# A change to a kernel

A Trainium2 kernel in raw Bass. Each change is traced through the code before it is run; then its result is given, and at the end why.

## The inputs

From the reference program:

~~~python
D_MODEL = 1024
BATCH = 1
SEQ = 512
DEPTH = 1
DEC_BATCH = 1
DEC_SEQ = 64
PAST_LEN = 512
CHUNK = 64
WINDOW = 128
WIN_CHUNKS = WINDOW // CHUNK
ATTN_HEADS = 8
ATTN_KV_HEADS = 2
ATTN_GROUP = ATTN_HEADS // ATTN_KV_HEADS
ATTN_HEAD_DIM = 64
RET_HEADS = 4
RET_KEY_DIM = 128
RET_VALUE_DIM = 256
RET_ROPE_BASE = 10000.0
FFN_HIDDEN = ((8 * D_MODEL + 3 * 256 - 1) // (3 * 256)) * 256
PLE_DIM = 256
NORM_EPS = 1e-6
GN_EPS = 1e-5
IN_SIZES = (ATTN_HEADS * ATTN_HEAD_DIM, ATTN_KV_HEADS * ATTN_HEAD_DIM, ATTN_KV_HEADS * ATTN_HEAD_DIM,
            RET_HEADS * RET_KEY_DIM, RET_HEADS * RET_KEY_DIM, RET_HEADS * RET_VALUE_DIM,
            RET_HEADS * RET_VALUE_DIM, D_MODEL, D_MODEL)
D_IN = sum(IN_SIZES)
kernel_name = 'swa_sink_retention_hybrid_stream_step'
_drawn_inputs = setup_inputs
def setup_inputs(seed: int = 0) -> dict:
    key = jax.random.key(seed)
    ks = jax.random.split(key, 24)
    f32 = jnp.float32
    n_win = min(WINDOW, PAST_LEN)
    def nrm(k, shape, scale):
        return jax.random.normal(k, shape, f32) * scale
    def gain(k):
        return 1.0 + nrm(k, (DEPTH, D_MODEL), 0.01)
    return {
        'x_prompt': nrm(ks[0], (BATCH, SEQ, D_MODEL), 1.0),
        'x_sample': nrm(ks[1], (DEC_BATCH, DEC_SEQ, D_MODEL), 1.0),
        'p_prompt': nrm(ks[2], (DEPTH, BATCH, SEQ, PLE_DIM), 1.0),
        'p_sample': nrm(ks[3], (DEPTH, DEC_BATCH, DEC_SEQ, PLE_DIM), 1.0),
        'cache_attn_k': nrm(ks[4], (DEPTH, DEC_BATCH, n_win, ATTN_KV_HEADS, ATTN_HEAD_DIM), 1.0),
        'cache_attn_v': nrm(ks[5], (DEPTH, DEC_BATCH, n_win, ATTN_KV_HEADS, ATTN_HEAD_DIM), 1.0),
        'state_ret': nrm(ks[6], (DEPTH, DEC_BATCH, RET_HEADS, RET_KEY_DIM, RET_VALUE_DIM), 0.5),
        'g_mix_pre': gain(ks[7]),
        'w_in': nrm(ks[8], (DEPTH, D_MODEL, D_IN), D_MODEL ** -0.5),
        'attn_sinks': nrm(ks[9], (DEPTH, ATTN_HEADS), 1.0),
        'w_branch_attn': nrm(ks[10], (DEPTH, ATTN_HEADS * ATTN_HEAD_DIM, D_MODEL), (ATTN_HEADS * ATTN_HEAD_DIM) ** -0.5),
        'w_branch_ret': nrm(ks[11], (DEPTH, RET_HEADS * RET_VALUE_DIM, D_MODEL), (RET_HEADS * RET_VALUE_DIM) ** -0.5),
        'w_out': nrm(ks[12], (DEPTH, D_MODEL, D_MODEL), D_MODEL ** -0.5),
        'g_mix_post': gain(ks[13]),
        'g_ffn_pre': gain(ks[14]),
        'w_ffn_gate': nrm(ks[15], (DEPTH, D_MODEL, FFN_HIDDEN), D_MODEL ** -0.5),
        'w_ffn_up': nrm(ks[16], (DEPTH, D_MODEL, FFN_HIDDEN), D_MODEL ** -0.5),
        'w_ffn_down': nrm(ks[17], (DEPTH, FFN_HIDDEN, D_MODEL), FFN_HIDDEN ** -0.5),
        'g_ffn_post': gain(ks[18]),
        'w_ple_proj': nrm(ks[19], (DEPTH, PLE_DIM, D_MODEL), PLE_DIM ** -0.5),
        'w_ple_gate': nrm(ks[20], (DEPTH, D_MODEL, D_MODEL), D_MODEL ** -0.5),
    }
def setup_inputs(seed=0):
    import zlib
    import numpy as np
    out = dict(_drawn_inputs(seed))
    spreads = {}
    factors = {'g_mix_pre': 3.462,
     'attn_sinks': 8.0,
     'g_mix_post': 6.909,
     'g_ffn_pre': 7.156,
     'g_ffn_post': 8.0}
    for name, (base, spread) in spreads.items():
        noise = np.random.default_rng([zlib.crc32(name.encode()), seed]).standard_normal(out[name].shape)
        drawn = base * np.exp(spread * noise) if base else spread * noise
        out[name] = __import__('jax').numpy.asarray(drawn.astype(out[name].dtype))
    for name, factor in factors.items():
        out[name] = (out[name] * factor).astype(out[name].dtype)
    return out
~~~

## The kernel

This version passes the check below. Parts that the changes do not touch are left out, as marked.

~~~python
from contextlib import ExitStack
import numpy as np
import concourse.bass as bass
from concourse import mybir
F32 = mybir.dt.float32
F32R = mybir.dt.float32r
ALU = mybir.AluOpType
ACT = mybir.ActivationFunctionType
P = 128
D = 1024
SEQ, DEC = 512, 64
ROWS = SEQ + DEC
# ... lines 13 to 17 left out
GROUP = HEADS // KV
# ... lines 19 to 54 left out
T_ALL = T_ROT + 2 * ROWS
MASKED = -1.0e30
def tables():
    t = np.zeros((P, T_ALL), np.float32)
    t[:, T_ID:T_ID + P] = np.eye(P)
    m = np.arange(P, dtype=np.float64)
    for h in range(RH):
        lg = np.log1p(-np.exp2(-5.0 - h))
        diff = m[None, :] - m[:, None]
        t[:, T_DEC + h * P:T_DEC + (h + 1) * P] = np.where(
            diff >= 0, np.exp(lg * np.maximum(diff, 0)), 0.0) * RK ** -0.5
        t[:, T_QD + h * P:T_QD + (h + 1) * P] = np.exp(lg * (m + 1))[None, :]
        t[:, T_KD + h] = np.exp(lg * (P - 1 - m)) * RK ** -0.5
        t[:, T_KDS + h] = np.where(m < DEC, np.exp(lg * np.maximum(DEC - 1 - m, 0)), 0.0) * RK ** -0.5
        t[:, T_GL + h] = np.exp(lg * P)
        t[:, T_GLS + h] = np.exp(lg * DEC)
    k = np.arange(KW)[None, :]
    late = np.arange(P)[:, None] >= 64
    own = np.where(late, k >= 64, k < 192)
    t[:, T_MASK:T_MASK + KW] = np.where(own & (k >= P), 0.0, MASKED)
    t[:, T_MASK + KW:T_MASK + 2 * KW] = np.where(own, 0.0, MASKED)
    t[:, T_MASK + 2 * KW:T_MASK + 3 * KW] = np.where(k < P + DEC, 0.0, MASKED)
    half = RK // 2
    inv = (1.0 / (np.float32(10000.0) ** np.linspace(0.0, 1.0, half, dtype=np.float32))).astype(np.float32)
    ang = (np.arange(ROWS, dtype=np.float32)[None, :] * inv[:, None]).astype(np.float32)
    cos, sin = np.cos(ang.astype(np.float64)), np.sin(ang.astype(np.float64))
    t[:, T_ROT:T_ROT + ROWS] = np.concatenate([cos, cos])
    t[:, T_ROT + ROWS:T_ALL] = np.concatenate([-sin, sin])
    return t
def unit(base, step=0, i=0):
    return base // 2 + (step // 2) * i, base % 2
def span(start, size):
    return slice(start, start + size) if isinstance(start, int) else bass.ds(start, size)
def wait(eng, sem, value):
    if not (isinstance(value, int) and value <= 0):
        eng.wait_ge(sem, value)
PLACES = [
    [("att", "A", 0), ("ret", "A", 0)],
    [("att", "N", 0)],
    [("ret", "B", 0), ("ret", "A", 1), ("ret", "N", 0)],
    [("att", "B", 0), ("ret", "C", 0)],
    [("att", "C", 0), ("ret", "B", 1), ("ret", "A", 2), ("ret", "N", 1)],
    [("ret", "C", 1), ("att", "A", 1)],
    [("ret", "B", 2), ("ret", "A", 3), ("ret", "N", 2)],
    [("ret", "C", 2), ("att", "N", 1)],
    [("att", "B", 1), ("ret", "B", 3), ("ret", "A", 4), ("ret", "N", 3)],
    [("ret", "C", 3), ("att", "C", 1)],
    [("ret", "B", 4), ("ret", "N", 4), ("v", None, 0)],
    [("ret", "C", 4), ("v", None, 1)],
]
BRANCH_TILES = (0, 5, 10, GROUP + KD)
def earlier_use(c):
    return 1 if c == 0 else 2
def block_size(b):
    if isinstance(b, int) and b == 0:
        return P, P, KW, {1: P}
    if isinstance(b, int) and b == RH:
# ... lines 112 to 118 stand in the diff
PLE_FIRST = 6
FFN_BANK = {(0, 0): 0, (1, 0): 1, (2, 0): 2, (3, 0): 3, (0, 1): 4, (1, 1): 5, (2, 1): 0, (3, 1): 1,
            (4, 0): 2, (4, 1): 3, (5, 0): 4, (5, 1): 5}
PA0, PS1, PS2, PA1, PS4, PS3, PB1 = range(PRODUCTS)
def group_of(i):
    return next(g for g, tiles in enumerate(GROUPS) if i in tiles)
def down_tiles(n):
    return len(GROUPS[n // KD])
def event_order():
    def both(kind, cs):
        return [(kind, c, h) for c in cs for h in range(2)]
    def split(kind, cs):
        return [(kind, c, h) for h in range(2) for c in cs]
    order = both("out", range(4)) + split("out", range(4, KD)) + both("ple", range(PLE_FIRST))
    order += [("ffn", n, 0) for n in range(4)] + both("ple", range(PLE_FIRST, KD))
    order += [("ffn", n, 1) for n in range(4)] + both("ffn", range(4, 2 * PLAIN))
    for g, tiles in enumerate(GROUPS):
        order += [("prod", i, t) for i in tiles if i >= PLAIN for t in range(PRODUCTS)]
        c0 = KD * g
        order += both("down", range(c0, c0 + KD)) if g < 2 else \
            both("down", range(c0, c0 + 4)) + split("down", range(c0 + 4, c0 + KD))
    return order + split("gate", range(4)) + both("gate", range(4, KD - 1)) + [("gate", KD - 1, 1), ("gate", KD - 1, 0)]
def use_order():
    order = [("out", c) for c in range(KD)] + [("ffn", n) for n in range(2 * PLAIN)]
    for g, tiles in enumerate(GROUPS):
        order += [("prod", i, t) for i in tiles if i >= PLAIN for t in range(PRODUCTS)]
        order += [("down", KD * g + c) for c in range(KD)]
    return order + [("gate", c) for c in range(KD)]
EVENTS = event_order()
EVENT = {e: n + 1 for n, e in enumerate(EVENTS)}
def last_event(u):
    return EVENT[u] if u[0] == "prod" else EVENT[u + (1,)]
def weight_places():
    quarter, made, freed = {}, {}, {}
    reader = [0] * 8
    q = 0
    for n, u in enumerate(use_order()):
        made[u] = U_OUT + n + 1
        if u[0] == "gate":
            if u[1] >= 4:
                before = ("down", 2 * KD + u[1])
                quarter[u], freed[u] = quarter[before], last_event(before)
            continue
        size = 1 if u[0] == "prod" else 2
        q += q % size
        quarter[u] = q % 8
        freed[u] = max(reader[(q + i) % 8] for i in range(size))
        for i in range(size):
            reader[(q + i) % 8] = last_event(u)
        q += size
    return quarter, made, freed
QUARTER, MADE, FREED = weight_places()
def raw_places():
    place, count, freed = {}, {}, {}
    used = [U_OUT - 1, U_OUT, 0, 0]
    loads = [U_OUT // 2, U_OUT // 2, 0, 0]
    r = 0
    for u in use_order():
        if u[0] == "prod" and u[2] > 1 or u[0] == "gate" and u[1] >= 4:
# ... lines 178 to 181 left out
        used[s] = MADE[("prod", u[1], PRODUCTS - 1)] if u[0] == "prod" else MADE[u]
# ... lines 183 to 185 left out
def bank_turns():
# ... lines 187 to 189 left out
    for e in EVENTS:
        if e[0] == "prod":
            b = e[2]
        else:
# ... lines 194 to 197 left out
            if e[0] == "ffn":
# ... lines 199 to 212 left out
S_STEP = {PS1: 0, PS2: 1, PS4: 2, PS3: 3}
def encoder_layer(nc, x_p, x_s, p_p, p_s, cache_k, cache_v, state_in, g_mix_pre, w_in, sinks_in,
                  w_ba, w_br, w_out, g_mix_post, g_ffn_pre, w_fg, w_fu, w_fd, g_ffn_post, w_pp, w_pg,
                  table_in, scratch, y_p, y_s, k_p, v_p, r_p, k_s, v_s, r_s):
    with ExitStack() as ctx:
        base = (nc.sbuf_base + 63) // 64 * 64
        cursor = [base]
        def place(name, shape, dt=F32, at=None):
            size = int(np.prod(shape[1:])) * 4
# ... lines 222 to 305 left out
        yh = place("yh", [P, KD, ROWS], F32R, at=c_at)
        ml = place("ml", [P, KD, ROWS], F32R, at=e_at)
        yl = place("yl", [P, KD, ROWS], F32R, at=d_at)
# ... lines 309 to 316 left out
        t_low_part = place("t_low_part", [P, 2, KD // 2, HALF], at=fh_at + PLAIN * ROWS * 4)
        t_high_part = place("t_high_part", [P, 2, KD // 2, HALF], at=fl_at + PLAIN * ROWS * 4)
# ... lines 319 to 401 left out
        t_ready, t_hi, t_lo, s_ready = sem("t_ready"), sem("t_hi"), sem("t_lo"), sem("s_ready")
        gate_ready, u3_ready, f_ready, f_hi, f_lo = (
            sem("gate_ready"), sem("u3_ready"), sem("f_ready"), sem("f_hi"), sem("f_lo"))
# ... lines 405 to 452 left out
        def _(sp):
# ... lines 454 to 518 left out
            for n in range(2 * PLAIN):
                load_two(("ffn", n), (wfg_v, wfu_v)[n % 2], P * (n // 2))
            for g, tiles in enumerate(GROUPS):
                for i in tiles:
                    if i >= PLAIN:
                        load_two(("prod", i, 0), wfg_v, P * i)
                        load_two(("prod", i, 1), wfu_v, P * i)
# ... lines 526 to 548 left out
        def _(pe):
# ... lines 550 to 773 left out
            def weight(u, k):
# ... lines 775 to 778 left out
                hi, lo = (whi, wlo) if s < 2 else (whi2, wlo2)
                return hi[:, s % 2, at:at + P], lo[:, s % 2, at:at + P]
# ... lines 781 to 785 left out
            def open_bank(e):
# ... lines 787 to 789 left out
                elif b == PB1:
# ... lines 791 to 796 left out
            def half_unit(kind, c, h, x_h, x_l, ks=KD, ready=None, hooks={}):
                e = (kind, c, h)
                pe.wait_ge(lo_ready, MADE[(kind, c)])
                open_bank(e)
                for k in range(ks):
                    if ready is not None:
                        ready(k)
                    ins = triple(e, weight((kind, c), k), x_h[:, k, cols(h)], x_l[:, k, cols(h)], k == 0, k == ks - 1)
                    if k == ks - 1:
                        done(ins, e)
                    if k in hooks:
                        hooks[k]()
# ... lines 809 to 812 left out
                    for c, h in jobs:
                        e = (kind, c, h)
                        if k == 0:
                            pe.wait_ge(lo_ready, MADE[(kind, c)])
                            open_bank(e)
                        ins = triple(e, weight((kind, c), k), x_h[:, k, cols(h)], x_l[:, k, cols(h)], k == 0, k == ks - 1)
                        if k == ks - 1:
                            done(ins, e)
                    if k in hooks:
                        hooks[k]()
            def half_sums_of(h, ready):
                pe.wait_ge(*ready)
                for i in range(HT):
                    at = h * HALF + i * HP
                    ins = nc.tensor.matmul(side[h][0:HP, HALF + i:HALF + i + 1], sqacc[:, at:at + HP], ones[:, 0:1],
                                           start=True, stop=True)
                ins.then_inc(half_sums[h], 1)
            def half_factor(h, n):
                pe.wait_ge(half_rstd[h], n + 1)
                for i in range(HT):
                    ins = nc.tensor.matmul(side[h][:, i * HP:(i + 1) * HP],
                                           rstd[0:HP, HT * h + i:HT * h + i + 1].to_broadcast([HP, P]),
                                           ident[0:HP, 0:HP], start=True, stop=True)
                ins.then_inc(half_bcast[h], 1)
            several("out", ((0, 0), (0, 1)), yh, ml, ready=lambda k: pe.wait_ge(m_lo, k + 1))
            for c in range(1, 4):
                for h in range(2):
                    half_unit("out", c, h, yh, ml)
            for c in range(4, KD):
                half_unit("out", c, 0, yh, ml)
            pe.wait_ge(ret_gated, 5 * RH + CREDIT)
            pe.wait_ge(ret_norm, 5 * RH + CREDIT)
            pe.wait_ge(ret_state, 5 * RH + CREDIT)
            half_unit("out", 4, 1, yh, ml, hooks={4: lambda: half_sums_of(0, (sq_added, 10))})
            half_unit("out", 5, 1, yh, ml, hooks={1: lambda: half_factor(0, 0)})
            half_unit("out", 6, 1, yh, ml)
            half_unit("out", 7, 1, yh, ml)
            pe.wait_ge(ple_lo, KP)
            pe.wait_ge(pl_ready, KP)
            behind = {(1, 1): lambda: half_sums_of(0, (sqr_added, 7)), (2, 1): lambda: half_sums_of(1, (sq_added, 14)),
                      (3, 0): lambda: half_factor(0, 1), (4, 1): lambda: half_factor(1, 0),
                      (6, 0): lambda: half_factor(1, 1)}
            def ple_units(cs):
                for c in cs:
                    for h in range(2):
                        e = ("ple", c, h)
                        open_bank(e)
                        for k in range(KP):
                            at = slice(c * P, (c + 1) * P)
                            ins = triple(e, (whi_p[:, k, at], wlo_p[:, k, at]), ph[:, k, cols(h)], pl[:, k, cols(h)],
                                         k == 0, k == KP - 1)
                        done(ins, e)
                        if (c, h) in behind:
                            behind[(c, h)]()
            ple_units(range(PLE_FIRST))
            several("ffn", [(n, 0) for n in range(4)], yh, yl, ready=lambda k: pe.wait_ge(y_lo, k + 1),
                    hooks={6: lambda: half_sums_of(1, (sqr_added, 14))})
# ... lines 870 to 878 stand in the diff
                       PS4: (yh[:, upper, r1], yl[:, upper, r1]), PS1: (th[:, 0], tl[:, 0]),
                       PS2: (th[:, 1], tl[:, 1]), PS3: (th[:, 2], tl[:, 2]), PB1: (th[:, 3], tl[:, 3])}
            def product(i, t):
                e = ("prod", i, t)
                pe.wait_ge(lo_ready, MADE[e])
                if i == PLAIN and t in (PS1, PS2, PS3, PB1):
                    pe.wait_ge(t_lo, (PS1, PS2, PS3, PB1).index(t) + 1)
                open_bank(e)
                x_h, x_l = factors[t]
                for k in range(KD // 2):
# ... lines 889 to 895 stand in the diff
                        for t in range(PRODUCTS):
                            product(i, t)
                c0, ks = KD * g, len(tiles)
                several("down", ((c0, 0), (c0, 1)), fh, fl, ks, ready=lambda k: f_wait(tiles[k]))
                for c in range(c0 + 1, c0 + (KD if g < 2 else 4)):
                    for h in range(2):
                        half_unit("down", c, h, fh, fl, ks)
            for c in range(c0 + 4, c0 + KD):
                half_unit("down", c, 0, fh, fl, ks)
            half_unit("down", c0 + 4, 1, fh, fl, ks, hooks={4: lambda: half_sums_of(0, (sq_added, 24))})
            half_unit("down", c0 + 5, 1, fh, fl, ks, hooks={1: lambda: half_factor(0, 2)})
            half_unit("down", c0 + 6, 1, fh, fl, ks)
            half_unit("down", c0 + 7, 1, fh, fl, ks)
            def y_transposes(n):
                pe.wait_ge(y_ready, n + 1)
                wait(pe, y_rows, n - 1)
                for i in range(HT):
                    ins = nc.tensor.transpose(side[n % 2][0:HP, i * P:(i + 1) * P],
                                              yt[:, n % 2, i * HP:(i + 1) * HP], ident)
                ins.then_inc(y_t, 1)
            several("gate", ((0, 0), (1, 0)), yh, yl, ready=lambda k: pe.wait_ge(y_lo, 2 * KD + k + 1),
                    hooks={5: lambda: half_sums_of(1, (sq_added, 28))})
            several("gate", ((2, 0), (3, 0)), yh, yl, hooks={0: lambda: half_factor(1, 2)})
            several("gate", ((0, 1), (1, 1)), yh, yl, ready=lambda k: pe.wait_ge(y_lo, 3 * KD + k + 1))
            several("gate", ((2, 1), (3, 1)), yh, yl, hooks={1: lambda: y_transposes(0), 3: lambda: y_transposes(1),
                                                             5: lambda: y_transposes(2), 7: lambda: y_transposes(3)})
            half_unit("gate", 4, 0, yh, yl, hooks={1: lambda: y_transposes(4), 4: lambda: y_transposes(5)})
            half_unit("gate", 4, 1, yh, yl, hooks={1: lambda: y_transposes(6), 3: lambda: y_transposes(7),
                                                   5: lambda: y_transposes(8)})
            for n in range(10, 2 * KD):
                half_unit(*Y_ORDER[n], yh, yl, hooks={4: lambda: y_transposes(n - 1)})
            y_transposes(2 * KD - 1)
            assert seen[0] == len(EVENTS)
        @block.scalar
        def _(act):
            def split_hi(vs, n=KD * P):
                v, s = vs
                act.wait_ge(loaded[s], 32 * (v + 1))
                wait(act, unit_done, 2 * v + s - 1)
                nc.scalar.activation(whi[:, s, 0:n], raw[:, s, 0:n], ACT.Copy).then_inc(hi_ready, 1)
            def settled():
                act.sem_inc(act_passed, 1)
            act.dma_start(ident, table_in[:, T_ID:T_ID + P]).then_inc(ident_in, 16)
            act.dma_start(g_row[0:KD, :], g_mix_pre[0].rearrange("(k p) -> k p", p=P)).then_inc(gain_in, 16)
            for s_ in (state_p_out, state_s_out):
                act.sem_inc(s_, 16 * CREDIT)
            def row_squares(r):
                size = P if r < RT - 1 else DEC
                for q in range(QUARTERS):
                    act.wait_ge(x_in[q], 32)
                wait(act, squares_ready, r)
                nc.scalar.activation(square[0:size, :], x_row[0:size, r, :], ACT.Square,
                                     accum_out=rowsum[0:size, r:r + 1]).then_inc(squares_ready, 1)
            act.wait_ge(init_done, 1)
            nc.scalar.activation(preload[:, :], zeros[:, 0:1], ACT.Copy)
            act.wait_ge(gain_ready, 1)
            for k in range(KD):
# ... lines 953 to 1074 left out
            def merged(c):
                act.wait_ge(m_ready, c + 1)
                settled()
                nc.scalar.activation(yh[:, span(c, 1), :].rearrange("p a n -> p (a n)"), ta[:, :], ACT.Copy).then_inc(m_hi, 1)
# ... lines 1079 to 1092 left out
            def gate_operand(c):
                if c < 2:
                    act.wait_ge(lo_ready, MADE[("prod", FT - 1, PB1)])
                elif c < 4:
                    act.wait_ge(f_lo, PLAIN + FT)
# ... lines 1098 to 1102 left out
            def hi(u):
                if u in (("out", 0), ("out", 1)):
                    act.wait_ge(unit_done, U_OUT - 1 + u[1])
                elif u in (("out", 2), ("out", 3)):
                    act.wait_ge(unit_done, U_OUT)
                elif FREED[u] > 0:
                    act.wait_ge(pe_done, FREED[u])
                q = QUARTER[u]
                dst = hi_of(q)
                if u[0] != "prod":
                    n = (down_tiles(u[1]) if u[0] == "down" else KD) * P
                    act.wait_ge(loaded[RAW[u]], LOADS[u])
                    nc.scalar.activation(dst[:, 0:n], raw_of(RAW[u])[:, 0:n], ACT.Copy).then_inc(hi_ready, 1)
                elif u[2] in (PA0, PA1, PB1):
                    part = ("prod", u[1], 1 if u[2] == PB1 else 0)
                    act.wait_ge(loaded[RAW[part]], LOADS[part])
                    at = 0 if u[2] == PA0 else QUART
                    nc.scalar.activation(dst[:, 0:QUART], raw_of(RAW[part])[:, at:at + QUART], ACT.Copy).then_inc(hi_ready, 1)
                else:
                    act.wait_ge(s_ready, 4 * (u[1] - PLAIN) + S_STEP[u[2]] + 1)
                    nc.scalar.activation(dst[:, 0:QUART], s_sum[:, S_STEP[u[2]], :], ACT.Copy).then_inc(hi_ready, 1)
            hi(("out", 0))
            hi(("out", 1))
            merged(7)
            hi(("out", 2))
            hi(("out", 3))
# ... lines 1129 to 1139 left out
            for c in range(4):
                out_tile(c, 0)
                out_tile(c, 1)
                hi(("out", c + 4))
                if c == 1:
                    act.wait_ge(ple_in, 32)
                    for k in range(KP):
                        nc.scalar.activation(whi_p[:, k, :], raw_p[:, k, :], ACT.Copy).then_inc(ple_hi, 1)
            for c in range(4, KD):
                out_tile(c, 0)
            def res_square(k, h):
                n = KD * h + k
                act.wait_ge(res_ready, n + 1)
                if n >= 3:
                    act.wait_ge(sqr_added, (KD - 1) * ((n - 3) // KD) + max((n - 3) % KD, 1))
                nc.scalar.activation(sq_res[:, n % 3, :], res[:, k, cols(h)], ACT.Square).then_inc(sqr_ready, 1)
            def y_high(k, h, src, n, ready):
                act.wait_ge(ready, n + 1)
                nc.scalar.activation(yh[:, k, cols(h)], src[:, k, cols(h)], ACT.Copy).then_inc(y_hi, 1)
            def ple_tile(c, h):
                e = ("ple", c, h)
                act.wait_ge(pe_done, EVENT[e])
                nc.scalar.activation(proj[:, c, cols(h)], bank_of(e), ACT.Copy).then_inc(bank_read[BANK[e]], 1)
            out_tile(4, 1)
            hi(("ffn", 0))
            res_square(0, 0)
            res_square(1, 0)
            out_tile(5, 1)
            hi(("ffn", 1))
            for k in range(2, 5):
                res_square(k, 0)
            out_tile(6, 1)
            hi(("ffn", 2))
            for k in range(5, KD):
                res_square(k, 0)
            out_tile(7, 1)
            hi(("ffn", 3))
            for n in range(7):
                ple_tile(n // 2, n % 2)
            for k in range(5):
                y_high(k, 0, wide, k, yn_ready)
                ple_tile((k + 7) // 2, (k + 7) % 2)
            for k in range(5, KD):
                y_high(k, 0, wide, k, yn_ready)
            nc.scalar.activation(sq_out[:, 0, 0:1], ones[:, 0:1], ACT.Silu)
            for k in range(KD):
                res_square(k, 1)
            def gate_silu(i, h):
                e = ("ffn", 2 * i, h)
                act.wait_ge(pe_done, EVENT[e])
                if i > 0:
                    before = ("ffn", 2 * i - 1, h)
                    act.wait_ge(bank_read[BANK[before]], TURN[before] + 1)
                nc.scalar.activation(tb[:, cols(h)], bank_of(e), ACT.Silu).then_inc(bank_read[BANK[e]], 1)
            def f_half(i, h):
                e = ("ffn", 2 * i + 1, h)
                act.wait_ge(bank_read[BANK[e]], TURN[e] + 1)
                nc.scalar.activation(fh[:, i, cols(h)], ta[:, cols(h)], ACT.Copy).then_inc(f_hi, 1)
            def t_high(t):
                act.wait_ge(t_ready, 4)
                nc.scalar.activation(th[:, t], t_full(t), ACT.Copy).then_inc(t_hi, 1)
            gate_silu(0, 0)
            for n in range(2 * PLE_FIRST, 2 * KD):
                ple_tile(n // 2, n % 2)
            for k in range(6):
                y_high(k, 1, wide, KD + k, yn_ready)
            f_half(0, 0)
            for k in range(6, KD):
# ... lines 1208 to 1233 stand in the diff
            def f_high(i):
                act.wait_ge(f_ready, i - PLAIN + 1)
                nc.scalar.activation(fh[:, i - GROUPS[group_of(i)][0], :], ta[:, :], ACT.Copy).then_inc(f_hi, 1)
            def product_out(i, t, first, last):
                e = ("prod", i, t)
                if t == PA0:
                    copy_out(e, kept[:, 0, :])
                if t == PA0 and not first:
                    f_high(i - 1)
                if not last:
                    hi(("prod", i + 1, t))
                elif t in (1, 3, 5, 6):
                    hi(("down", KD * group_of(i) + (1, 3, 5, 6).index(t)))
                if t == PS3:
                    for p in (PA1, PS4):
                        gate = ("prod", i, p)
                        act.wait_ge(bank_read[BANK[gate]], TURN[gate] + 1)
                    nc.scalar.activation(tb[:, :], zt[:, 1, :], ACT.Silu).then_inc(gate_ready, 1)
            for g, tiles in enumerate(GROUPS):
                pairs = [i for i in tiles if i >= PLAIN]
                for i in pairs:
                    for t in range(PRODUCTS):
                        product_out(i, t, i == pairs[0], i == pairs[-1])
                f_high(pairs[-1])
                c0 = KD * g
                if g == 0:
                    act.wait_ge(res_parked, 32)
                if g < 2:
                    for c in range(KD):
                        for h in range(2):
                            e = ("down", c0 + c, h)
                            if g == 0:
                                copy_out(e, wd[:, c, cols(h)])
                        if c < 4:
                            hi(("down", c0 + c + 4))
                        else:
                            first_products(tiles[-1] + 1, c - 4)
            def down_square(c, h):
                e = ("down", 2 * KD + c, h)
                act.wait_ge(bank_read[BANK[e]], TURN[e] + 1)
                if c == 0:
                    dst = sqacc[:, cols(h)]
                else:
                    n = SQUARES.index((c, h))
                    act.wait_ge(sq_added, len(SQUARES) + max(n - 1, 0))
                    dst = sq_out[:, n % 2, :]
                nc.scalar.activation(dst, wd[:, c, cols(h)], ACT.Square).then_inc(sq_ready, 1)
            for c in range(4):
                down_square(c, 0)
                down_square(c, 1)
                hi(("down", 2 * KD + c + 4))
            gate_operand(0)
            for c in range(4, KD):
                down_square(c, 0)
                if c == 4:
                    gate_operand(1)
# ... lines 1290 to 1334 left out
        def _(dve):
# ... lines 1336 to 1531 left out
            def branch_parts(tiles):
                for k in tiles:
                    dst, hi, src = (al[:, k, :], ah[:, k, :], o_att[:, k, :]) if k < GROUP else \
                        (rl[:, k - GROUP, :], rh[:, k - GROUP, :], o_ret[:, k - GROUP, :])
                    dve.wait_ge(branch_hi, k + 1)
                    nc.vector.tensor_tensor(dst, src, hi.bitcast(F32), ALU.subtract).then_inc(branch_lo, 1)
# ... lines 1538 to 1560 left out
            def merged_lo(c):
                dve.wait_ge(m_hi, c + 1)
                dst = ml[:, span(c, 1), :].rearrange("p a n -> p (a n)")
                hi = yh[:, span(c, 1), :].bitcast(F32).rearrange("p a n -> p (a n)")
                nc.vector.tensor_tensor(dst, ta[:, :], hi, ALU.subtract).then_inc(m_lo, 1)
# ... lines 1566 to 1597 left out
            def lo(u):
                dve.wait_ge(hi_ready, MADE[u])
                q = QUARTER[u]
                dst, high = lo_of(q), hi_of(q).bitcast(F32)
                if u[0] != "prod":
                    n = (down_tiles(u[1]) if u[0] == "down" else KD) * P
                    src = raw_of(RAW[u])
                else:
                    n = QUART
                    if u[2] in (PA0, PA1):
                        src = raw_of(RAW[("prod", u[1], 0)])[:, (0 if u[2] == PA0 else QUART):]
                    elif u[2] == PB1:
                        src = raw_of(RAW[("prod", u[1], 1)])[:, QUART:]
                    else:
                        src = s_sum[:, S_STEP[u[2]], :]
                nc.vector.tensor_tensor(dst[:, 0:n], src[:, 0:n], high[:, 0:n], ALU.subtract).then_inc(lo_ready, 1)
            for c in range(2, 4):
                lo(("out", c))
# ... lines 1616 to 1621 left out
            for c in range(4):
# ... lines 1623 to 1630 left out
                lo(("out", c + 4))
# ... lines 1632 to 1653 left out
            def y_low(k, h, src, m):
                dve.wait_ge(y_hi, 2 * KD * m + KD * h + k + 1)
                nc.vector.tensor_tensor(yl[:, k, cols(h)], src[:, k, cols(h)], yh[:, k, cols(h)].bitcast(F32),
# ... lines 1657 to 1678 left out
            residual(KD - 1, 0, wide, res, KD, 0, res_ready)
            for k in range(5, KD):
                add_res_square(k, 0)
            lo(("ffn", 0))
            lo(("ffn", 1))
            half_var_of(0, 1)
            add_square(7, 1)
            lo(("ffn", 2))
            half_var_of(1, 0)
            lo(("ffn", 3))
            for k in range(KD):
                normed(k, 0)
                if k > 0:
                    y_low(k - 1, 0, wide, 0)
            y_low(KD - 1, 0, wide, 0)
            for k in range(KD):
                scale(k, 1, wide, 0)
                if k > 0:
                    residual(k - 1, 1, wide, res, KD, 0, res_ready)
                if k > 3:
                    add_res_square(k - 3, 1)
            residual(KD - 1, 1, wide, res, KD, 0, res_ready)
            for k in range(5, KD):
                add_res_square(k, 1)
            half_var_of(1, 1)
            def f_half(i, h, n):
                gate, up_ = ("ffn", 2 * i, h), ("ffn", 2 * i + 1, h)
                dve.wait_ge(bank_read[BANK[gate]], TURN[gate] + 1)
                dve.wait_ge(pe_done, EVENT[up_])
                wait(dve, f_lo, (0, 1, 0, 3, 2, 4)[n])
                nc.vector.tensor_tensor(ta[:, cols(h)], bank_of(up_), tb[:, cols(h)], ALU.mult).then_inc(bank_read[BANK[up_]], 1)
            def f_half_low(i, h, n):
                dve.wait_ge(f_hi, n + 1)
                nc.vector.tensor_tensor(fl[:, i, cols(h)], ta[:, cols(h)], fh[:, i, cols(h)].bitcast(F32),
                                        ALU.subtract).then_inc(f_lo, 1)
            def t_sum(t):
                lower, upper = slice(0, KD // 2), slice(KD // 2, KD)
                if t in (1, 3):
                    dve.wait_ge(t_ready, t)
                    nc.vector.scalar_tensor_tensor(t_full(t), t_full(t // 2), -1.0, wide[:, upper, cols((1 - t // 2) % 2)],
                                                   ALU.mult, ALU.subtract).then_inc(t_ready, 1)
                else:
                    first, second = ((0, 0), (1, 1))[t // 2], (0, 1)
                    nc.vector.tensor_tensor(t_full(t), wide[:, upper if first[0] else lower, cols(first[1])],
                                            wide[:, lower, cols(1)], ALU.subtract).then_inc(t_ready, 1)
            def t_low(t):
                dve.wait_ge(t_hi, t + 1)
                dve.wait_ge(proj_parked, 16 * KD)
                nc.vector.tensor_tensor(tl[:, t], t_full(t), th[:, t].bitcast(F32), ALU.subtract).then_inc(t_lo, 1)
            for k in range(KD):
                normed(k, 1)
                if k > 0:
                    y_low(k - 1, 1, wide, 0)
                if k == 4:
                    f_half(0, 0, 0)
            y_low(KD - 1, 1, wide, 0)
# ... lines 1735 to 1752 stand in the diff
                    dve.wait_ge(loaded[RAW[part]], LOADS[part])
                a0, a1 = raw_of(RAW[a])[:, 0:QUART], raw_of(RAW[a])[:, QUART:2 * QUART]
                b0, b1 = raw_of(RAW[b])[:, 0:QUART], raw_of(RAW[b])[:, QUART:2 * QUART]
                s1, s2 = s_sum[:, S_STEP[PS1], :], s_sum[:, S_STEP[PS2], :]
                first, second = {PS1: (b0, b1), PS2: (s1, a0), PS4: (s2, a1), PS3: (a0, b0)}[t]
                if t in (PS2, PS4):
                    dve.wait_ge(s_ready, 4 * (i - PLAIN) + S_STEP[t])
                nc.vector.tensor_tensor(s_sum[:, S_STEP[t], :], first, second, ALU.add).then_inc(s_ready, 1)
            def product_operand(i, t):
                if t == PA0:
                    sum_of(i, PS1)
                elif t == PS1:
                    sum_of(i, PS2)
                elif t == PS2:
                    sum_of(i, PS4)
                elif t == PA1:
                    sum_of(i, PS3)
                lo(("prod", i, t))
# ... lines 1771 to 1786 stand in the diff
                nc.vector.tensor_tensor(fl[:, n, :], ta[:, :], fh[:, n, :].bitcast(F32), ALU.subtract).then_inc(f_lo, 1)
            def u_sums(i):
                p1, p5, p6 = (("prod", i, t) for t in (PA0, PS1, PS2))
                n = i - PLAIN
                dve.wait_ge(bank_read[BANK[p1]], TURN[p1] + 1)
                dve.wait_ge(pe_done, EVENT[p6])
                nc.vector.tensor_tensor(kept[:, 2, :], bank_of(p6), kept[:, 0, :], ALU.add).then_inc(bank_read[BANK[p6]], 1)
                dve.wait_ge(bank_read[BANK[p6]], TURN[p6] + 1)
                nc.vector.tensor_tensor(kept[:, 1, :], bank_of(p5), kept[:, 2, :], ALU.add).then_inc(bank_read[BANK[p5]], 1)
            def gate_sum(i):
                p5, p2, p3 = (("prod", i, t) for t in (PS1, PA1, PS4))
                dve.wait_ge(bank_read[BANK[p5]], TURN[p5] + 1)
                dve.wait_ge(pe_done, EVENT[p3])
                nc.vector.tensor_tensor(zt[:, 1, cols(0)], bank_of(p2), kept[:, 0, :], ALU.add).then_inc(bank_read[BANK[p2]], 1)
                nc.vector.tensor_tensor(zt[:, 1, cols(1)], bank_of(p3), kept[:, 1, :], ALU.add).then_inc(bank_read[BANK[p3]], 1)
            def up_late(i):
                p7 = ("prod", i, PS3)
                dve.wait_ge(pe_done, EVENT[p7])
                nc.vector.tensor_tensor(kept[:, 3, :], bank_of(p7), kept[:, 2, :], ALU.add).then_inc(u3_ready, 1)
                nc.vector.tensor_tensor(up[:, cols(1)], bank_of(p7), kept[:, 1, :], ALU.add).then_inc(bank_read[BANK[p7]], 1)
            def f_out(i):
                n = i - PLAIN
                p4, p7 = ("prod", i, PB1), ("prod", i, PS3)
                dve.wait_ge(pe_done, EVENT[p4])
                dve.wait_ge(u3_ready, n + 1)
                nc.vector.tensor_tensor(up[:, cols(0)], bank_of(p4), kept[:, 3, :], ALU.add).then_inc(bank_read[BANK[p4]], 1)
                dve.wait_ge(bank_read[BANK[p4]], TURN[p4] + 1)
                dve.wait_ge(gate_ready, n + 1)
                dve.wait_ge(f_lo, PLAIN + i)
                nc.vector.scalar_tensor_tensor(ta[:, :], up[:, :], -1.0, tb[:, :], ALU.mult, ALU.mult).then_inc(f_ready, 1)
            def product_out(i, t, first, last):
                if t == PS2:
                    u_sums(i)
                elif t == PS4:
                    gate_sum(i)
                elif t == PS3:
                    up_late(i)
                elif t == PB1:
                    f_out(i)
                if not last:
                    product_operand(i + 1, t)
                elif t in (1, 3, 5, 6):
                    lo(("down", KD * group_of(i) + (1, 3, 5, 6).index(t)))
                if t == PA0 and not first:
                    f_low(i - 1)
            for g, tiles in enumerate(GROUPS):
                pairs = [i for i in tiles if i >= PLAIN]
                for i in pairs:
                    for t in range(PRODUCTS):
                        product_out(i, t, i == pairs[0], i == pairs[-1])
                f_low(pairs[-1])
                c0 = KD * g
                if g < 2:
                    for c in range(KD):
                        for h in range(2):
                            e = ("down", c0 + c, h)
# ... lines 1843 to 1846 left out
                        if c < 4:
                            lo(("down", c0 + c + 4))
                        else:
                            first_products(tiles[-1] + 1, c - 4)
# ... lines 1851 to 1860 left out
            for c in range(4):
# ... lines 1862 to 1865 left out
                lo(("down", 2 * KD + c + 4))
# ... lines 1867 to 1916 left out
        def _(pool):
# ... lines 1918 to 2040 left out
            pool.wait_ge(pe_done, EVENT[("prod", FT - 1, PRODUCTS - 1)])
# ... lines 2042 to 2070 left out
~~~

## The check

Each version is built for the chip and then run in the instruction-level simulator with its race detector on. The run must end, and the outputs must be finite and agree with the reference within bounds. A version can fail by a data race, a semaphore race, a deadlock, NaN or inf, wrong values, a read of memory that it has not written, or a refusal by the build. The simulator fills memory that was never written with NaN and refuses most reads of bytes that still belong to an earlier tile.

## Change 1, to the kernel above

~~~diff
--- before.py
+++ after.py
@@ -112,7 +112,7 @@
         return DEC, 0, P + DEC, {0: P, 1: DEC}
     return P, 0, KW, {0: P, 1: P}
 GROUPS = (range(0, 8), range(8, 15), range(15, 22))
-PLAIN = 3
+PLAIN = 2
 QUART = KD // 2 * P
 HT, HP = 3, HALF // 3
 PRODUCTS = 7
@@ -870,9 +870,6 @@
             ple_units(range(PLE_FIRST, KD))
             several("ffn", ((0, 1), (1, 1)), yh, yl, ready=lambda k: pe.wait_ge(y_lo, KD + k + 1))
             several("ffn", ((2, 1), (3, 1)), yh, yl)
-            for n in (4, 5):
-                for h in range(2):
-                    half_unit("ffn", n, h, yh, yl)
             lower, upper = slice(0, KD // 2), slice(KD // 2, KD)
             r0, r1 = cols(0), cols(1)
             factors = {PA0: (yh[:, lower, r0], yl[:, lower, r0]), PA1: (yh[:, upper, r0], yl[:, upper, r0]),
@@ -889,7 +886,7 @@
                     ins = triple(e, weight(e, k), x_h[:, k, :], x_l[:, k, :], k == 0, k == KD // 2 - 1)
                 done(ins, e)
             def f_wait(i):
-                pe.wait_ge(f_lo, (3, 4, 6)[i] if i < PLAIN else PLAIN + i + 1)
+                pe.wait_ge(f_lo, (3, 4)[i] if i < PLAIN else PLAIN + i + 1)
             for g, tiles in enumerate(GROUPS):
                 for i in tiles:
                     if i >= PLAIN:
@@ -1208,26 +1205,24 @@
                 y_high(k, 1, wide, KD + k, yn_ready)
             gate_silu(1, 0)
             f_half(1, 0)
-            hi(("ffn", 4))
-            hi(("ffn", 5))
-            gate_silu(0, 1)
-            f_half(0, 1)
-            t_high(0)
-            t_high(1)
-            gate_silu(1, 1)
-            f_half(1, 1)
-            t_high(2)
-            t_high(3)
             def first_products(i, n):
                 for t in ((PA0, PS1), (PS2, PA1), (PS4, PS3), (PB1,))[n]:
                     hi(("prod", i, t))
-            for n in range(3):
-                first_products(PLAIN, n)
-            gate_silu(2, 0)
-            gate_silu(2, 1)
-            first_products(PLAIN, 3)
-            f_half(2, 0)
-            f_half(2, 1)
+            hi(("prod", PLAIN, PA0))
+            hi(("prod", PLAIN, PS1))
+            t_high(0)
+            t_high(1)
+            gate_silu(0, 1)
+            f_half(0, 1)
+            hi(("prod", PLAIN, PS2))
+            hi(("prod", PLAIN, PA1))
+            hi(("prod", PLAIN, PS4))
+            gate_silu(1, 1)
+            t_high(2)
+            f_half(1, 1)
+            hi(("prod", PLAIN, PS3))
+            t_high(3)
+            hi(("prod", PLAIN, PB1))
             def copy_out(e, dst):
                 act.wait_ge(pe_done, EVENT[e])
                 nc.scalar.activation(dst, bank_of(e), ACT.Copy).then_inc(bank_read[BANK[e]], 1)
@@ -1735,18 +1730,6 @@
             f_half_low(0, 0, 0)
             f_half(1, 0, 1)
             f_half_low(1, 0, 1)
-            t_sum(0)
-            t_sum(1)
-            lo(("ffn", 4))
-            t_sum(2)
-            t_sum(3)
-            lo(("ffn", 5))
-            f_half(0, 1, 2)
-            f_half_low(0, 1, 2)
-            t_low(0)
-            t_low(1)
-            f_half(1, 1, 3)
-            f_half_low(1, 1, 3)
             def sum_of(i, t):
                 a, b = (("prod", i, n) for n in range(2))
                 for part in (a, b):
@@ -1771,16 +1754,25 @@
             def first_products(i, n):
                 for t in ((PA0, PS1), (PS2, PA1), (PS4, PS3), (PB1,))[n]:
                     product_operand(i, t)
-            first_products(PLAIN, 0)
-            first_products(PLAIN, 1)
-            f_half(2, 0, 4)
-            f_half(2, 1, 5)
+            product_operand(PLAIN, PA0)
+            t_sum(0)
+            t_sum(1)
+            t_sum(2)
+            t_sum(3)
+            product_operand(PLAIN, PS1)
+            t_low(0)
+            f_half(0, 1, 2)
+            f_half_low(0, 1, 2)
+            product_operand(PLAIN, PS2)
+            t_low(1)
+            product_operand(PLAIN, PA1)
+            product_operand(PLAIN, PS4)
+            f_half(1, 1, 3)
+            f_half_low(1, 1, 3)
             t_low(2)
-            first_products(PLAIN, 2)
+            product_operand(PLAIN, PS3)
             t_low(3)
-            first_products(PLAIN, 3)
-            f_half_low(2, 0, 4)
-            f_half_low(2, 1, 5)
+            product_operand(PLAIN, PB1)
             def f_low(i):
                 dve.wait_ge(f_hi, PLAIN + i + 1)
                 n = i - GROUPS[group_of(i)][0]
~~~

### Trace

1. The diff, hunk by hunk.
- `PLAIN = 2`: plain FFN tiles become 0 and 1. It moves `event_order`, `use_order`, `t_low_part`/`t_high_part`, the `s_ready`, `f_ready`, `f_hi` and `f_lo` values, and the SP loads.
- TensorE: the `half_unit("ffn", 4/5, ...)` calls go; `f_wait` uses `(3, 4)`.
- ScalarE: `hi` of ffn 4 and 5, `gate_silu(2, *)` and `f_half(2, *)` go. The seven `hi(("prod", PLAIN, t))` are interleaved with `t_high`, `gate_silu` and `f_half`.
- VectorE: both `lo(("ffn", 4/5))` and the tile 2 halves go; `t_sum` moves behind `product_operand(PLAIN, PA0)`.
- VectorE: the `product_operand` calls are interleaved with `t_low` and `f_half`.

2. Do events and issue still match? `both("ffn", range(4, 4))` is empty. EVENTS then runs ffn 0..3 half 1 and straight on to `("prod", 2, PA0)`. TensorE issues (0,1),(1,1), then (2,1),(3,1), then products from i = 2. They match, so `seen[0] == len(EVENTS)` is not disturbed. The leftover `FFN_BANK` keys (4,*) and (5,*) are only unused entries.

3. Do operands match `use_order`? After ffn 3 comes `t in range(7)`: PA0, PS1, PS2, PA1, PS4, PS3, PB1. New ScalarE order: PA0, PS1, (t_high), PS2, PA1, PS4, (...), PS3, PB1. VectorE's order is identical. Every `hi_ready` and `lo_ready` increment therefore lands on its own MADE value.

4. `f_lo` and `f_hi`. The plain halves are n = 0..3: (0,0), (1,0), (0,1), (1,1). Tile 0 is whole at 3 and tile 1 at 4, which is `(3, 4)[i]`. Tile 2 brings the count to 5 = PLAIN+2+1; tile 7 to 10; tile 21 to 24 = `PLAIN + FT`. `f_low(2)` waits `f_hi` 5, again four halves plus one. `f_out(2)` waits `f_lo` 4, so `ta` is free. In `f_half`, the tuple entries 0, 1, 0, 3 for n = 0..3 protect `ta`: n = 1 rewrites cols(0) after low 0, and n = 3 rewrites cols(1) after low 2. All counts agree.

5. Do the t buffers collide with f? Their offset is now 2*576*4 = 4608 B. Each part is 2*4*288*4 = 9216 B, ending at 13824, inside the 18432 B of eight tiles. `f_half` writes fh tiles 0 and 1, bytes 0..4607, so there is no overlap. Tile 2 of fh and fl does lie on the parts. `f_high(2)` waits `f_ready` 1. `f_out(2)` precedes that, having waited `pe_done` of PB1, and TensorE opened PB1 only after `t_lo` 4. Every `t_low` read, and through `t_hi` every `t_high` read, is over before tile 2 is written. What else once shared bytes 4608..6911 stands in left-out placement lines.

6. `s_ready`. `product_operand(2, PA0)` makes sum PS1 (1); PS1 makes PS2 after waiting 1; PS2 makes PS4 after waiting 2; PA1 makes PS3 (4). ScalarE waits 1, 2, 3 and 4 before PS1, PS2, PS4 and PS3. `hi(PS2)` needs 2, made in VectorE's PS1 step before that step's `lo(PS1)`. No sum waits on a later `hi`.

7. Can the new interleaving cycle? ScalarE after `f_half(1, 0)`: `hi(PA0)`, `hi(PS1)`, then `t_high(0)` with `t_ready` 4. VectorE after `f_half_low(1, 0, 1)`: sum PS1, `lo(PA0)`, four `t_sum`, sum PS2, `lo(PS1)`, `t_low(0)`. `hi(PS1)` needs only sum PS1, and the `t_sum` calls need only `lo(PA0)` before them, so `t_ready` reaches 4.
Next ScalarE does `t_high(1)`, `gate_silu(0, 1)`, `f_half(0, 1)`; VectorE, after `t_low(0)`, reaches `f_half(0, 1, 2)`, which waits for that silu and lets ScalarE's copy proceed. Then PS2, PA1 and PS4 run on both, `t_low(1)` needing the earlier `t_high(1)`. `gate_silu(1, 1)` precedes `f_half(1, 1)` on ScalarE and feeds VectorE's n = 3. `t_high(2)` precedes `t_low(2)`, PS3 follows, `t_high(3)` precedes `t_low(3)`. No cycle between the two.

8. Does a TensorE wait close a cycle? Products begin at quarter position 24: PA0 to PB1 take quarters 0..6. PA0 and PS1 are freed by ffn 0 half 1, PS2 and PA1 by ffn 1, PS4 and PS3 by ffn 2, PB1 by ffn 3. All four half-1 units are computed from `y_lo` 16, complete before these `hi` calls. Units (2,1) and (3,1) reuse banks 0 and 1, read earlier by `gate_silu(0, 0)` and VectorE's `f_half(0, 0)`. Product PA0 in bank 0 needs `gate_silu(1, 1)`, which ScalarE reaches without any product. Product PS1 in bank 1 needs VectorE's `f_half(1, 1)`, equally independent. `t_lo` 1..4 are met in order.

9. Is `th` written too early? Formerly ScalarE waited for ffn (1,1) through `hi(("ffn", 5))` before `t_high(0)`. Now `hi(PA0)` gives only ffn (0,1). That unit's last triple follows `y_lo` 16, so all y_low reads are ordered, and `t_ready` 4 covers the `t_sum` reads of `wide`. The buffer under `th` is placed in left-out lines. `tl` keeps its `proj_parked` wait.

10. Is `s_sum` written too early? Sum PS1 now precedes the `proj_parked` wait. Before it VectorE has waited `f_hi` 2, and ScalarE had by then copied out all `ple` tiles, so PLE multiplications are ordered. Its placement is left out. No printed line shows an overlap.

11. Later quarters. Group 0 has 42 products, positions 24..65, no pad; tile 7 is at 59..65. Down 0 takes 66, 67 (quarters 2, 3), freed by (6,PB1) and (7,PA0) and made at t = 1. Down 1 waits (7,PS2) at t = 3; down 2 waits (7,PS4) at t = 5; down 3 waits (7,PB1) at t = 6. Every such product already has its operand: tile 6's turn made those of tile 7, and tile 5's turn that of (6,PB1). Group 1 runs 82..130, pads to 132; group 2 runs 148..196, pads to 198. Each two-quarter unit starts even, so none wraps. Downs 4..7 reuse quarters of downs 0..3 by computed FREED values.

12. Raw slots. The two loads of ffn 4 and 5 are replaced by the two parts of tile 2: the load count before `down` 0 is 8+4+12 = 24 against 8+6+10 = 24. SP's loop uses the same `PLAIN` split, so load order and `use_order` agree. The removed loads lose their readers and waits together. The slot formula itself is left out.

13. `tb`. `gate_silu(1, 1)` waits for VectorE's read of (0,1). The first product silu on `tb` follows `f_half(1, 1)`, whose wait shows VectorE read `tb` too. Closed.

14. Weighing: no printed line gives a fault. The riskiest new accesses are the shifted t parts, closed against tile 2 by `pe.wait_ge(t_lo, ...)` and `f_ready`, and the early `s_sum` write, partly resting on left-out placements. The forecast is that the version passes; the residual danger is a race on a hidden alias.

Verdict before the run: it passes the check (chance of passing: 80 in 100).

### Result

The version passed the check. It also gave the right result on a Trainium2 chip.

## Why change 1 passed

A near version read memory that it had not written, or went out of bounds:

~~~text
RuntimeError: Attempt to read data for sbuf tensor wide_117 (id: 74) accessed memory that's potentially conflicting with
  - th_132 (line 226, 
~~~

From that version to this one:

~~~diff
--- before.py
+++ after.py
@@ -1194,5 +1194,5 @@
                 nc.scalar.activation(fh[:, i, cols(h)], ta[:, cols(h)], ACT.Copy).then_inc(f_hi, 1)
             def t_high(t):
-                act.wait_ge(t_ready, t + 1)
+                act.wait_ge(t_ready, 4)
                 nc.scalar.activation(th[:, t], t_full(t), ACT.Copy).then_inc(t_hi, 1)
             gate_silu(0, 0)
@@ -1209,8 +1209,8 @@
                 for t in ((PA0, PS1), (PS2, PA1), (PS4, PS3), (PB1,))[n]:
                     hi(("prod", i, t))
+            hi(("prod", PLAIN, PA0))
+            hi(("prod", PLAIN, PS1))
             t_high(0)
-            hi(("prod", PLAIN, PA0))
             t_high(1)
-            hi(("prod", PLAIN, PS1))
             gate_silu(0, 1)
             f_half(0, 1)
@@ -1755,16 +1755,16 @@
                 for t in ((PA0, PS1), (PS2, PA1), (PS4, PS3), (PB1,))[n]:
                     product_operand(i, t)
+            product_operand(PLAIN, PA0)
             t_sum(0)
             t_sum(1)
-            product_operand(PLAIN, PA0)
+            t_sum(2)
+            t_sum(3)
+            product_operand(PLAIN, PS1)
             t_low(0)
-            product_operand(PLAIN, PS1)
             f_half(0, 1, 2)
             f_half_low(0, 1, 2)
+            product_operand(PLAIN, PS2)
             t_low(1)
-            product_operand(PLAIN, PS2)
-            t_sum(2)
             product_operand(PLAIN, PA1)
-            t_sum(3)
             product_operand(PLAIN, PS4)
             f_half(1, 1, 3)
~~~

The easiest place to break is `th`. The near version's message names a read of `wide` conflicting with `th`, so the two share bytes, although the placement lines are left out. The last printed reads of `wide` are the four `t_sum` calls, and the first write of `th` is `t_high(0)`.

In this version `act.wait_ge(t_ready, 4)` stands before every `th` write. Since each `t_sum` increments `t_ready` once, all four reads are finished first. VectorE runs `t_sum(0)` to `t_sum(3)` before `t_low(0)`, and of the product steps only PA0's (sum PS1, then `lo` of PA0) stands before them. ScalarE issues `hi(("prod", PLAIN, PA0))` before `t_high(0)`, so the stronger wait closes no cycle.

The near version waited `t + 1`, and VectorE ran `t_sum(2)` after `t_low(1)`. `t_low(1)` waits `t_hi` 2, so `th[:, 0]` and `th[:, 1]` were certainly written before `t_sum(2)` read `wide`. The message does not name the instruction; `t_sum(2)` is likely. An ordered read of overwritten bytes is no race.

The deciding rule comes from the message (the tile's bytes already belong to another) and from the code's counts. The kernel before the change had the same wait of 4 and all four sums ahead of its first `t_low`.

The trace in hindsight. The forecast was right. Step 9 decided it: "`t_ready` 4 covers the `t_sum` reads of `wide`", and step 7 showed that the four sums need only `lo(PA0)`, so that wait can be met. Step 9 left the buffer under `th` open; the near message settles that `th` overlaps `wide`. Step 14 ranked the t parts and `s_sum` above it, although the near run shows that `th` over `wide` was the sharp edge. Steps 5, 10 and 12 rested partly on left-out placements or slot formulas; the pass shows no conflict there in the simulator, and the chip run gave the right result.

To carry over. When sums that read a buffer are moved among writes to a tile that may lie on the same bytes, check that the first write waits for the last read's count, and that no read stands behind a wait on those writes.
